# A change to a kernel

A Trainium2 kernel in Tile. Each change is traced through the code before it is run; then its result is given, and at the end why.

## The inputs

From the reference program:

~~~python
D_MODEL = 1024
BATCH = 1
SEQ = 2048
DEPTH = 1
CHUNK = 64
QBLOCK = 128
HEAD_DIM = 64
MIX_WIDTH = D_MODEL
A_HEADS = 4
A_WIDTH = A_HEADS * 2 * HEAD_DIM
B_HEADS = 8
B_WIDTH = B_HEADS * HEAD_DIM
IN_WIDTH = 6 * 512
D_FF = ((8 * D_MODEL // 3 + 255) // 256) * 256
PLE_DIM = 256
ROPE_THETA = 10000.0
LN_EPS = 1e-5
DEEPNORM_ALPHA = (2.0 * DEPTH) ** 0.25
DEEPNORM_BETA = (8.0 * DEPTH) ** -0.25
kernel_name = "hymba_diff_stickbreak_deepnorm_encoder"
_first_inputs = setup_inputs
_narrow_inputs = setup_inputs
~~~

The reference program's inputs, by name, type and shape:

~~~text
x: float32 [1, 2048, 1024]
p: float32 [1, 1, 2048, 256]
ln_emb_g: float32 [1024]
ln_emb_b: float32 [1024]
w_in: float32 [1, 1024, 3072]
lam_q1: float32 [1, 64]
lam_k1: float32 [1, 64]
lam_q2: float32 [1, 64]
lam_k2: float32 [1, 64]
subln_g: float32 [1, 128]
w_out: float32 [1, 1024, 1024]
ln1_g: float32 [1, 1024]
ln1_b: float32 [1, 1024]
w_ffn_gate: float32 [1, 1024, 2816]
w_ffn_up: float32 [1, 1024, 2816]
w_ffn_down: float32 [1, 2816, 1024]
ln2_g: float32 [1, 1024]
ln2_b: float32 [1, 1024]
w_ple_gate: float32 [1, 1024, 1024]
b_ple_gate: float32 [1, 1024]
w_ple_proj: float32 [1, 256, 1024]
ln3_g: float32 [1, 1024]
ln3_b: float32 [1, 1024]
~~~

## The kernel

This version passes the check below.

~~~python
import math
from contextlib import ExitStack
import numpy as np
import concourse.bass as bass
import concourse.tile as tile
from concourse import mybir
from concourse.masks import make_identity
F32 = mybir.dt.float32
F32R = mybir.dt.float32r
BF16 = mybir.dt.bfloat16
AF = mybir.ActivationFunctionType
ALU = mybir.AluOpType
AX = mybir.AxisListType
PSUM = bass.MemoryType.PSUM
DRAM = bass.MemoryType.DRAM
S = 2048
D = 1024
KT = D // 128
FF = 2816
NF = FF // 128
PLE = 256
TG = 512
NTG = S // TG
EPS = 1e-5
ALPHA = 2.0 ** 0.25
NEG = -1e30
LAM_INIT = 0.8 - 0.6 * math.exp(-0.3 * 0)
RS = 2.0 ** -11
PE = mybir.EngineType.PE
TAIL, GAP = 0.15, 4.0
LEADS = [(0.75, 3.0, (('b', 0, (0, 8), 1), ('a', (0, 1), (0, 4), 3), ('a', (2, 3), (0, 2), 1), ('a', (2, 3), (2, 4), 1))),
         (0.6, 3.0, (('b', 1, (0, 8), 1),)),
         (1.0, 5.0, (('a', (4, 5), (0, 4), 1), ('b', 2, (0, 4), 1))),
         (1.0, 5.0, (('b', 2, (4, 8), 1), ('a', (6, 7), (0, 4), 1))),
         (1.1, 3.0, (('b', 3, (0, 8), 1),))]
class Ring:
    def __init__(self, *pools):
        self.slots = [p for p, n in pools for _ in range(n)]
        self.sizes = dict((id(p), n) for p, n in pools)
        self.i = 0
    def tile(self, shape, dtype, name, tag):
        p = self.slots[self.i % len(self.slots)]
        self.i += 1
        return p.tile(shape, dtype, name=name, tag=tag, bufs=self.sizes[id(p)])
class Order:
    def __init__(self, tc):
        self.tc = tc
    def after(self, later, earlier):
        self.tc.add_manual_dep(later, earlier, mybir.DependencyInfo(
            mybir.DependencyClass.NoSync, mybir.DependencyReason.DATA), reason="Order")
    def traced(self, since):
        res = []
        for i in reversed(self.tc.nc.cur_bb.bb.instructions):
            if i.engine == PE:
                if i.name == since:
                    break
                res.append(i)
        return res
    def last(self):
        return next(i.name for i in reversed(self.tc.nc.cur_bb.bb.instructions) if i.engine == PE)
class Beside(Order):
    def __init__(self, tc, start, may):
        super().__init__(tc)
        self.start, self.may = start, may
        self.items, self.marks, self.kind = [], [], None
        self.end, self.pos, self.n = 0.0, 0.0, 0
    def lead(self, share, slack, items, cost=None, fresh=True):
        self.pos, self.items = self.end if fresh else min(self.pos, self.end), list(items)
        self.begin()
        self.share = share * (self.end - self.pos) / cost if cost else share
        self.pos -= self.share * slack
    def begin(self):
        while self.items and self.may(self.items[0]):
            item = self.items.pop(0)
            if item[0] != self.kind:
                self.kind = item[0]
                self.end += GAP
                if self.marks:
                    self.marks.append((self.end, self.marks[-1][1]))
            for c in self.start(*item[:3]):
                self.end += c * item[3]
                self.marks.append((self.end, self.last()))
    def fill(self, g):
        while True:
            self.begin()
            while self.n < len(self.marks) - 1 and self.marks[self.n + 1][0] <= self.pos:
                self.n += 1
            last = self.last()
            try:
                c = next(g)
            except StopIteration:
                return
            if self.marks and self.marks[self.n][0] <= self.pos:
                for i in self.traced(last):
                    self.after(i, self.marks[self.n][1])
            self.pos += self.share * c
class Tables(Order):
    def __init__(self, tc, scrap, src):
        super().__init__(tc)
        self.scrap, self.src = scrap, src
        self.func, self.gate, self.ops = None, None, []
    def run(self, func, **kw):
        act = self.tc.nc.scalar
        if func != self.func:
            g = act.activation(out=self.scrap, in_=self.src, func=func).ins
            for i in self.ops:
                self.after(g, i)
            self.func, self.gate, self.ops = func, g.name, []
        i = act.activation(func=func, **kw).ins
        self.after(i, self.gate)
        self.ops.append(i.name)
def trunk(tc, ctx, a, out):
    nc = tc.nc
    vec, act, pe, pool, sync = nc.vector, nc.scalar, nc.tensor, nc.gpsimd, nc.sync
    def f(t):
        return t.bitcast(F32)
    def pools(es, side="left"):
        return lambda n, bufs, **kw: es.enter_context(
            tc.tile_pool(name=n, bufs=bufs, reuse_waits="tile", side=side, **kw))
    const = ctx.enter_context(tc.tile_pool(name="const", bufs=1))
    dram = ctx.enter_context(tc.tile_pool(name="scratch", bufs=1, space=DRAM))
    h0_d = dram.tile([S, D], F32, name="h0_d")
    qA_d = dram.tile([8, 2, 64, S], F32, name="qA_d")
    kA_d = dram.tile([8, 2, 64, S], F32, name="kA_d")
    qB_d = dram.tile([8, 2, 64, S], F32, name="qB_d")
    kB_d = dram.tile([8, 2, 64, S], F32, name="kB_d")
    vA_d = dram.tile([S, 4, 2, 128], F32, name="vA_d")
    vB_d = dram.tile([S, 8, 2, 64], F32, name="vB_d")
    mix_d = dram.tile([KT, 128, S], F32, name="mix_d")
    hT_d = dram.tile([NTG - 1, KT, 128, 2, TG], F32, name="hT_d")
    ident = const.tile([128, 128], F32, name="ident")
    make_identity(nc, ident)
    identb = const.tile([128, 128], BF16, name="identb")
    vec.tensor_copy(identb, ident)
    maskA = const.tile([128, 64], BF16, name="maskA")
    pool.memset(maskA, 0.0)
    pool.memset(maskA[0:64], NEG)
    maskB = const.tile([128, 128], BF16, name="maskB")
    pool.memset(maskB, 0.0)
    pool.affine_select(out=maskB, in_=maskB, pattern=[[-1, 128]], base=-1, channel_multiplier=1,
                       compare_op=ALU.is_ge, fill=NEG)
    mhalf = const.tile([128, 4], F32, name="mhalf")
    pool.memset(mhalf, -0.5)
    epst = const.tile([128, 1], F32, name="epst")
    pool.memset(epst, EPS)
    ones = const.tile([128, 1], F32, name="ones")
    pool.memset(ones, 1.0)
    scrap = const.tile([128, 1], F32, name="scrap")
    pl = pools(ctx)
    rp, wpa, hp0 = pl("raw", 3), pl("wa", 5), pl("hT", 8)
    acc, gu, att, avp = (pl(n, b, space=PSUM) for n, b in (("acc", 2), ("gu", 2), ("att", 3), ("avp", 1)))
    four = Ring((acc, 2), (gu, 2))
    tables = Tables(tc, scrap, epst)
    def bank(p, shape, name):
        return p.tile(shape, F32, name=name, tag="bank")
    def mm3(ps, lh, ll, rh, rl, first, last):
        pe.matmul(ps, lh, rh, start=first, stop=False)
        pe.matmul(ps, lh, rl, start=False, stop=False)
        pe.matmul(ps, ll, rh, start=False, stop=last)
    def split(src, hi, lo, lo_eng=None, scale=None):
        if scale is None:
            act.activation(out=hi, in_=src, func=AF.Copy)
            (lo_eng or vec).tensor_tensor(out=lo, in0=src, in1=f(hi), op=ALU.subtract)
        else:
            act.activation(out=hi, in_=src, func=AF.Copy, scale=scale)
            (lo_eng or vec).scalar_tensor_tensor(out=lo, in0=src, scalar=scale, in1=f(hi),
                                                 op0=ALU.mult, op1=ALU.subtract)
    def load_gb(gp, *names):
        res = []
        for name in names:
            row = []
            for i in range(2):
                t = gp.tile([128, 512], F32, name="gb", tag="gb")
                sync.dma_start(out=t, in_=a[name][:, 512 * i:512 * i + 512].to_broadcast([128, 512]))
                row.append(t)
            res.append(row)
        return res
    hs = [slice(0, 512), slice(512, 1024)]
    def layer_norm(sp, src, dst, g, b):
        st = sp.tile([128, 2, 6], F32, name="st", tag="st")
        for j in range(2):
            vec.bn_stats(out=st[:, j], in_=src[:, hs[j]])
        mv = sp.tile([128, 2], F32, name="mv", tag="mv")
        vec.bn_aggr(out=mv, in_=st)
        rstd = sp.tile([128, 2], F32, name="rstd", tag="rstd")
        vec.tensor_scalar(out=rstd[:, 1:2], in0=mv[:, 1:2], scalar1=EPS, scalar2=None, op0=ALU.add)
        pool.tensor_tensor(out=rstd[:, 0:1], in0=rstd[:, 1:2], in1=mhalf[:, 0:1], op=ALU.pow)
        for j in range(2):
            vec.scalar_tensor_tensor(out=src[:, hs[j]], in0=src[:, hs[j]], scalar=mv[:, 0:1], in1=g[j],
                                     op0=ALU.subtract, op1=ALU.mult)
        for j in range(2):
            vec.scalar_tensor_tensor(out=dst[:, hs[j]], in0=src[:, hs[j]], scalar=rstd[:, 0:1], in1=b[j],
                                     op0=ALU.mult, op1=ALU.add)
    def to_T(hp, src_tiles, res):
        for k in range(KT):
            ps = bank(att, [128, TG], "ps")
            for j in (3, 0, 1, 2):
                pe.transpose(ps[:, 128 * j:128 * j + 128], src_tiles[j][:, 128 * k:128 * k + 128], ident)
            t = hp.tile([128, 2, TG], F32R, name="hT", tag="hT")
            split(ps, t[:, 0], t[:, 1])
            res.append(t)
            yield 0.44
    def load_w(wp, src, tag="w"):
        n = list(src.shape[1:])
        raw = rp.tile([128] + n, F32, name="raw", tag="raw")
        sync.dma_start(out=raw, in_=src)
        w = wp.tile([128, 2] + n, F32R, name="w", tag=tag)
        split(raw, w[:, 0], w[:, 1], lo_eng=pool)
        return w
    def drain(g):
        for _ in g:
            pass
    def merge(*streams):
        drain(merged(*streams))
    def merged(*streams):
        st = [[x[0], float(x[1]), 0.0, x[2] if len(x) > 2 else 0.0] for x in streams]
        while st:
            s = min(st, key=lambda s: s[3] + (1 - s[3]) * s[2] / s[1])
            try:
                cost = next(s[0])
                s[2] += cost
                yield cost
            except StopIteration:
                st.remove(s)
    def w_cols(wp, w0, n, tag="w"):
        if n == 512:
            return [load_w(wp, a["w_in"][128 * k:128 * k + 128, w0:w0 + n], tag) for k in range(KT)]
        ws = [load_w(wp, a["w_in"][256 * k:256 * k + 256, w0:w0 + n].rearrange("(r p) c -> p r c", p=128), tag)
              for k in range(KT // 2)]
        return [w[:, :, r] for w in ws for r in range(2)]
    def project(c, hT, tg, wp, op, pp, js=None, ws=None):
        c0 = tg * TG
        if c in (0, 1):
            cs = op.tile([128, 2, TG], F32, name="cs", tag="cs", bufs=1)
            sync.dma_start(out=cs[:, 0], in_=a["cos"][:, c0:c0 + TG])
            sync.dma_start(out=cs[:, 1], in_=a["sin"][:, c0:c0 + TG])
            dst = qA_d if c == 0 else kA_d
            for j in js:
                ws = ws or w_cols(wp, 512 * c + 256 * j, 256)
                ps = []
                for hf in range(2):
                    p_ = bank(pp, [128, TG], "pj")
                    m0 = 128 * hf
                    for k in range(KT):
                        mm3(p_, ws[k][:, 0, m0:m0 + 128], ws[k][:, 1, m0:m0 + 128],
                            hT[k][:, 0], hT[k][:, 1], k == 0, k == KT - 1)
                        yield 0.65
                    ps.append(p_)
                t = [op.tile([128, 2, TG], F32, name=f"rt{i}", tag="hl") for i in range(2)]
                for i in range(2):
                    vec.tensor_tensor(out=t[i][:, 0], in0=ps[i], in1=cs[:, i], op=ALU.mult)
                    vec.tensor_tensor(out=t[1 - i][:, 1], in0=ps[i], in1=cs[:, 1 - i], op=ALU.mult)
                pool.tensor_tensor(out=t[0][:, 0], in0=t[0][:, 0], in1=t[1][:, 0], op=ALU.subtract)
                pool.tensor_tensor(out=t[0][:, 1], in0=t[0][:, 1], in1=t[1][:, 1], op=ALU.add)
                for hf in range(2):
                    hl = op.tile([128, 2, TG], F32R, name="hl", tag="hl")
                    split(t[0][:, hf], hl[:, 0], hl[:, 1], scale=0.125 if c == 0 else None)
                    for s in range(2):
                        sync.dma_start(out=dst[4 * j:4 * j + 4, s, 32 * hf:32 * hf + 32, c0:c0 + TG],
                                       in_=f(hl[:, s]))
            return
        if c in (3, 4):
            dst = qB_d if c == 3 else kB_d
            for j in range(2):
                ws = w_cols(wp, 512 * c + 256 * j, 256)
                for m in range(2 * j, 2 * j + 2):
                    p_ = bank(pp, [128, TG], "pj")
                    m0 = 128 * (m % 2)
                    for k in range(KT):
                        mm3(p_, ws[k][:, 0, m0:m0 + 128], ws[k][:, 1, m0:m0 + 128],
                            hT[k][:, 0], hT[k][:, 1], k == 0, k == KT - 1)
                        yield 0.65
                    hl = op.tile([128, 2, TG], F32R, name="hl", tag="hl")
                    split(p_, hl[:, 0], hl[:, 1], scale=0.125 if c == 3 else None)
                    for s in range(2):
                        sync.dma_start(out=dst[2 * m:2 * m + 2, s, :, c0:c0 + TG], in_=f(hl[:, s]))
            return
        nh, hd, dst, n = (4, 128, vA_d, 512) if c == 2 else (4, 64, vB_d, 256)
        for i in range(512 // n):
            if n == 256:
                ws = w_cols(wp, 512 * c + n * i, n)
            for j in range(4):
                p_ = bank(pp, [128, n], "pj")
                t0 = 128 * j
                for k in range(KT):
                    mm3(p_, hT[k][:, 0, t0:t0 + 128], hT[k][:, 1, t0:t0 + 128],
                        ws[k][:, 0], ws[k][:, 1], k == 0, k == KT - 1)
                    yield 0.65 * n / 512
                hl = op.tile([128, nh, 2, hd], F32R, name="hl", tag="hl")
                split(p_.rearrange("p (h e) -> p h e", h=nh), hl[:, :, 0], hl[:, :, 1])
                sync.dma_start(out=dst[c0 + t0:c0 + t0 + 128, 4 * i:4 * i + 4], in_=f(hl))
    def stage_embed(hp, op):
        with ExitStack() as es:
            pl = pools(es, "right")
            xp, sp, gp, w1, w4 = (pl(n, b) for n, b in (("e_x", 4), ("e_s", 4), ("e_g", 4),
                                                            ("e_w", 8), ("e_w4", 4)))
            gb = []
            def load_x(tg, j):
                ht = xp.tile([128, D], F32, name="ht", tag="ht")
                r0 = tg * TG + j * 128
                sync.dma_start(out=ht, in_=a["x"][r0:r0 + 128])
                return ht
            def embed(tg, j, ht):
                layer_norm(sp, ht, ht, *gb)
                r0 = tg * TG + j * 128
                sync.dma_start(out=h0_d[r0:r0 + 128], in_=ht)
                return ht
            wres = {}
            def weights(c):
                if c not in wres:
                    wres[c] = w_cols(w1 if c == 2 else w4, 512 * c, 512 if c == 2 else 256, f"w{c}")
                return wres[c]
            def chunks(tg, hT, cs):
                for c in cs:
                    yield from project(c, hT, tg, None, op, four, (0,), weights(c))
            def spill(tg, hT):
                for k in range(KT):
                    sync.dma_start(out=hT_d[tg - 1, k], in_=f(hT[k]))
            def turn(tg, hT):
                tiles = [embed(tg, j, load_x(tg, j)) for j in range(4)]
                yield from to_T(hp, tiles, hT)
                if tg:
                    spill(tg, hT)
            def turn_first(tg, hT):
                hT.extend(hp.tile([128, 2, TG], F32R, name="hT", tag="hT") for _ in range(KT))
                xs = [load_x(tg, 0)]
                gb.extend(load_gb(gp, "ln_emb_g", "ln_emb_b"))
                for j in range(4):
                    if j + 1 < 4:
                        xs.append(load_x(tg, j + 1))
                    ht = embed(tg, j, xs[j])
                    if j == 0:
                        weights(2)
                    for i in range(2):
                        ps = bank(att, [128, 4, 128], "ps")
                        for k in range(4):
                            pe.transpose(ps[:, k], ht[:, 512 * i + 128 * k:512 * i + 128 * k + 128], ident)
                        for k in range(4):
                            t = hT[4 * i + k][:, :, 128 * j:128 * j + 128]
                            split(ps[:, k], t[:, 0], t[:, 1])
                spill(tg, hT)
            hT = []
            turn_first(NTG - 1, hT)
            for tg in range(NTG - 1, -1, -1):
                drain(chunks(tg, hT, (2,)))
                nxt = []
                if tg:
                    merge((chunks(tg, hT, (0, 1)), 20.8), (turn(tg - 1, nxt), 3.5))
                    hT = nxt
                else:
                    drain(chunks(tg, hT, (0, 1)))
            return hT
    QG = 256
    def group_a(qgs, heads, st, kp, ep, e1p, wp, sp, sc, tp):
        for h in range(*heads):
            for qg in qgs:
                box = []
                gens = [(scores_a(h, qg, box, kp, ep, e1p, sp, sc), 4 * (qg * 2 + 1.5) * 128 * 2 / 2400 + 0.2)]
                if st["sums"]:
                    gens.append(st["sums"])
                if st["tail"]:
                    gens.append((tail_a(*st["tail"], sp, tp), 1.0, TAIL))
                yield from merged(*gens)
                st["tail"], st["next"] = st["next"], []
                st["sums"] = (sums_a(h, qg, box, st["next"], kp, wp, sp, tp), (qg + 1) * 1.07, 0.25)
        if st["ends"]():
            yield from merged(st["sums"], (tail_a(*st["tail"], sp, tp), 1.0, TAIL))
            yield from tail_a(*st["next"], sp, tp)
            st.update(sums=None, tail=None, next=None)
    def scores_a(h, qg, box, kp, ep, e1p, sp, sc):
        q0 = qg * QG
        nk = [q0 + 128, q0 + 256]
        parts = range(0, nk[1], 512)
        es_, ls = {}, {}
        for m in (1, 0):
            qt = kp.tile([128, 2, QG], F32R, name="qt", tag="qt", bufs=4)
            for r in range(2):
                sync.dma_start(out=f(qt[64 * r:64 * r + 64]),
                               in_=qA_d[2 * h + m, :, :, q0:q0 + QG].rearrange("s d t -> d s t"))
            mx = []
            for t in range(2):
                es_[m, t] = [(e1p if m else ep)() for _ in range(0, nk[t], 1024)]
                mx.append(sp.tile([128, 4], F32, name="mx", tag="mx"))
            for i, k0 in enumerate(parts):
                kt = kp.tile([128, 512], F32R, name="kt", tag="kt", bufs=4)
                sync.dma_start(out=f(kt), in_=kA_d[2 * h + m, :, :, k0:k0 + 512].rearrange("s d t -> (s d) t"))
                for t in range(2):
                    w = min(512, nk[t] - k0)
                    diag = k0 + w == nk[t]
                    ps = bank(sc, [128, 512], "ps")
                    ks, qs = kt[:, :w], slice(128 * t, 128 * t + 128)
                    pe.matmul(ps[:, :w], qt[:, 0, qs], ks, start=True, stop=False)
                    pe.matmul(ps[:, :w], qt[:, 1, qs], ks, start=False, stop=not diag)
                    if diag:
                        pe.matmul(ps[:, w - 64:w], identb, maskA, start=False, stop=True)
                    e0 = k0 % 1024
                    vec.tensor_scalar(out=es_[m, t][k0 // 1024][:, e0:e0 + w], in0=ps[:, :w], scalar1=-1.0,
                                      scalar2=mx[t][:, i - 1:i] if i else 3.0e38, op0=ALU.mult, op1=ALU.min,
                                      accum_out=mx[t][:, i:i + 1])
                    yield w * 2 / 2400
            for t in range(2):
                l = sp.tile([128, 3], F32, name="l", tag="l")
                for i, e in enumerate(es_[m, t]):
                    e = e[:, :min(nk[t] - 1024 * i, 1024)]
                    tables.run(AF.Exp, out=e, in_=e, scale=-1.0, bias=mx[t][:, len(parts) - 1:len(parts)],
                               accum_out=l[:, i:i + 1])
                if len(es_[m, t]) > 1:
                    vec.tensor_tensor(out=l[:, 2:3], in0=l[:, 0:1], in1=l[:, 1:2], op=ALU.add)
                    l = l[:, 2:3]
                ls[m, t] = l[:, 0:1]
        l0s = sp.tile([128, 2], F32, name="l0s", tag="l0s")
        for t in range(2):
            r = sp.tile([128, 1], F32, name="r", tag="r")
            vec.reciprocal(out=r, in_=ls[1, t])
            vec.scalar_tensor_tensor(out=r, in0=ls[0, t], scalar=neglam, in1=r, op0=ALU.mult, op1=ALU.mult)
            vec.tensor_scalar(out=l0s[:, t:t + 1], in0=ls[0, t], scalar1=RS, scalar2=None, op0=ALU.mult)
            for i, (e0, e1) in enumerate(zip(es_[0, t], es_[1, t])):
                ks = slice(0, min(nk[t] - 1024 * i, 1024))
                vec.scalar_tensor_tensor(out=e0[:, ks], in0=e1[:, ks], scalar=r, in1=e0[:, ks],
                                         op0=ALU.mult, op1=ALU.add)
        box.extend((es_[0, 0], es_[0, 1], l0s))
    def sums_a(h, qg, box, tail, kp, wp, sp, tp):
        q0 = qg * QG
        ws, l0s = box[:2], box[2]
        av = bank(avp, [128, QG], "av")
        last = q0 // 128 + 1
        def turned(i):
            ps = bank(tp, [128, 2, QG], "pt")
            wt = wp.tile([128, 2, 2, QG], F32R, name="wt", tag="wt", bufs=2)
            for u in range(2):
                for j in range(2):
                    if i + u <= q0 // 128 + j:
                        k = i + u
                        pe.transpose(ps[:, u, 128 * j:128 * j + 128],
                                     ws[j][k // 8][:, 128 * (k % 8):128 * (k % 8) + 128], ident)
            if i + 1 < last:
                split(ps, wt[:, 0], wt[:, 1])
            else:
                split(ps[:, 0], wt[:, 0, 0], wt[:, 1, 0])
                split(ps[:, 1, 128:], wt[:, 0, 1, 128:], wt[:, 1, 1, 128:])
            return wt
        wts = [turned(0)]
        yield 0.43
        for i in range(0, last + 1, 2):
            if i % 4 == 0:
                vt = kp.tile([128, 4, 2, 128], F32R, name="vt", tag="vt", bufs=2)
                sync.dma_start(out=f(vt), in_=vA_d[128 * i:128 * i + 512, h].rearrange("(t p) s e -> p t s e", p=128))
            if i + 2 <= last:
                wts.append(turned(i + 2))
            wt = wts.pop(0)
            for u in range(2):
                c0 = 128 if i + u == last else 0
                mm3(av[:, c0:], vt[:, (i + u) % 4, 0], vt[:, (i + u) % 4, 1],
                    wt[:, 0, u, c0:], wt[:, 1, u, c0:], i + u == 0, i + u == last)
            yield 1.07 if i + 2 <= last else 0.64
        y = sp.tile([128, QG], F32, name="y", tag="y", bufs=2)
        act.activation(out=y, in_=av, func=AF.Copy)
        sq = sp.tile([128, QG], F32, name="sq", tag="sq", bufs=1)
        act.activation(out=sq, in_=av, func=AF.Square, scale=RS)
        tail.extend((h, q0, y, sq, l0s))
    def tail_a(h, q0, y, sq, l0s, sp, tp):
        ss = bank(tp, [128, 2], "ss")
        for t in range(2):
            pe.matmul(ss[:, t:t + 1], sq[:, 128 * t:128 * t + 128], ones, start=True, stop=True)
        le = sp.tile([128, 2], F32, name="le", tag="le", bufs=2)
        vec.scalar_tensor_tensor(out=le, in0=l0s, scalar=EPS, in1=l0s, op0=ALU.mult, op1=ALU.mult)
        den = sp.tile([128, 2], F32, name="den", tag="den", bufs=2)
        vec.scalar_tensor_tensor(out=den, in0=ss, scalar=1.0 / 128.0, in1=le, op0=ALU.mult, op1=ALU.add)
        rst = sp.tile([128, 2], F32, name="rst", tag="rst", bufs=2)
        pool.tensor_tensor(out=rst, in0=den, in1=mhalf[:, 0:2], op=ALU.pow)
        yield 0.5
        rb = bank(tp, [128, QG], "rb")
        for t in range(2):
            pe.transpose(rb[:, 128 * t:128 * t + 128], rst[:, t:t + 1].to_broadcast([128, 128]), ident)
        vec.scalar_tensor_tensor(out=y, in0=y, scalar=gs2, in1=rb, op0=ALU.mult, op1=ALU.mult)
        sync.dma_start(out=mix_d[h, :, q0:q0 + QG], in_=y)
        yield 0.4
    rot = [0]
    def group_b(tg, heads, ep, oms, sp, kp, wp, op, sc, tp):
        q0 = tg * TG
        blocks = [(h, c, sub) for h in range(*heads) for c in range(tg, -1, -1) for sub in range(2)]
        st = {}
        def scores(blk, u):
            h, c, sub = blk
            if sub == 0 and u == 0:
                if c == tg:
                    qt = kp.tile([128, 2, TG], F32R, name="qt", tag="qt", bufs=2)
                    for r in range(2):
                        sync.dma_start(out=f(qt[64 * r:64 * r + 64]),
                                       in_=qB_d[h, :, :, q0:q0 + TG].rearrange("s d t -> d s t"))
                    cy = sp.tile([128, 4], F32, name="cy", tag="cy") if tg else None
                    st["q"] = qt, cy
                kt = kp.tile([128, 512], F32R, name="kt", tag="kt", bufs=2)
                sync.dma_start(out=f(kt), in_=kB_d[h, :, :, 512 * c:512 * c + 512].rearrange("s d t -> (s d) t"))
                vt = kp.tile([128, 4, 2, 64], F32R, name="vt", tag="vt", bufs=3)
                sync.dma_start(out=f(vt), in_=vB_d[512 * c:512 * c + 512, h].rearrange("(t p) s e -> p t s e", p=128))
                st["k"] = kt, vt
            qt, cy = st["q"]
            kt, vt = st["k"]
            if u == 0:
                st[blk] = [], vt
            t = 2 * sub + u
            diag = c == tg
            w = 128 * (t + 1) if diag else 512
            ps = bank(sc, [128, 512], "ps")
            pe.matmul(ps[:, :w], qt[:, 0, 128 * t:128 * t + 128], kt[:, :w], start=True, stop=False)
            pe.matmul(ps[:, :w], qt[:, 1, 128 * t:128 * t + 128], kt[:, :w], start=False, stop=not diag)
            if diag:
                pe.matmul(ps[:, w - 128:w], identb, maskB, start=False, stop=True)
            om = oms[rot[0] % len(oms)]
            rot[0] += 1
            be = ep.tile([128, 512], F32, name="be", tag="be", bufs=6)
            pr = ep.tile([128, 513], F32, name="pr", tag="pr", bufs=2)
            tables.run(AF.Sigmoid, out=om[:, 512 - w:512], in_=ps[:, :w], scale=-1.0)
            tables.run(AF.Sigmoid, out=be[:, :w], in_=ps[:, :w])
            rev = om[:, 512:511 - w if w < 512 else None:-1]
            vec.tensor_tensor_scan(out=pr[:, w::-1], data0=rev, data1=rev,
                                   initial=1.0 if diag else cy[:, t:t + 1], op0=ALU.mult, op1=ALU.bypass)
            if c:
                vec.tensor_copy(out=cy[:, t:t + 1], in_=pr[:, 0:1])
            pool.tensor_tensor(out=be[:, :w], in0=be[:, :w], in1=pr[:, 1:w + 1], op=ALU.mult)
            st[blk][0].append(be)
            return w * 2 / 2400
        def turned(blk, p):
            h, c, sub = blk
            ws, vt = st[blk]
            pt = bank(tp, [128, 2, 256], "pt")
            wt = wp.tile([128, 2, 2, 256], F32R, name="wt", tag="wt")
            cut = c == tg and p == sub
            for u in range(2):
                for j in range(u if cut else 0, 2):
                    i = 2 * p + u
                    pe.transpose(pt[:, u, 128 * j:128 * j + 128], ws[j][:, 128 * i:128 * i + 128], ident)
            if cut:
                split(pt[:, 0], wt[:, 0, 0], wt[:, 1, 0])
                split(pt[:, 1, 128:], wt[:, 0, 1, 128:], wt[:, 1, 1, 128:])
            else:
                split(pt, wt[:, 0], wt[:, 1])
            return wt, cut
        def sums(blk, p, wt, cut):
            h, c, sub = blk
            vt = st[blk][1]
            if c == tg and sub == 0 and p == 0:
                st["av"] = bank(avp, [128, TG], "av")
            av = st["av"]
            for u in range(2):
                i = 2 * p + u
                c0 = 128 if cut and u else 0
                o = av[:, 256 * sub + c0:256 * sub + 256]
                vs = vt[:, i].rearrange("p s e -> p (s e)")
                pe.matmul(o, vs, wt[:, 0, u, c0:], start=c == tg and sub == 0 and i == 0, stop=False)
                pe.matmul(o, vs, wt[:, 1, u, c0:], start=False, stop=c == 0 and sub == 1 and i == pairs(blk) * 2 - 1)
        def pairs(blk):
            return blk[2] + 1 if blk[1] == tg else 2
        def finish(h):
            av = st["av"]
            y = op.tile([64, TG], F32, name="yb", tag="y")
            act.activation(out=y, in_=av[64:128], func=AF.Copy)
            vec.tensor_tensor(out=y, in0=av[0:64], in1=y, op=ALU.add)
            r0 = 64 * (h % 2)
            sync.dma_start(out=mix_d[4 + h // 2, r0:r0 + 64, q0:q0 + TG], in_=y)
        steps = [(blk, p) for blk in blocks for p in range(pairs(blk))]
        after = dict(zip(blocks, blocks[1:]))
        yield scores(blocks[0], 0)
        yield scores(blocks[0], 1)
        yield scores(blocks[1], 0)
        wt = turned(*steps[0])
        yield 0.44
        for n, (blk, p) in enumerate(steps):
            first, last = p == 0, p == pairs(blk) - 1
            nb = after.get(blk)
            if first and nb:
                yield scores(nb, 1)
            if last and nb and nb in after:
                yield scores(after[nb], 0)
            nx = turned(*steps[n + 1]) if n + 1 < len(steps) else None
            sums(blk, p, *wt)
            wt = nx
            yield 0.87
            if last and blk[1] == 0 and blk[2] == 1:
                finish(blk[0])
    def b_pools(es, name):
        pl = pools(es, "right")
        kp, ep, wp, sp, op, cp = (pl(name + n, b) for n, b in
                                  (("k", 2), ("e", 1), ("w", 2), ("s", 3), ("o", 1), ("c", 1)))
        oms = []
        for i in range(2):
            om = cp.tile([128, 513], F32, name=f"om{i}")
            pool.memset(om[:, 512:513], 1.0)
            oms.append(om)
        return lambda tg, heads, sc, tp: group_b(tg, heads, ep, oms, sp, kp, wp, op, sc, tp)
    def a_pools(es, name, n, ends, *more):
        pl = pools(es, "right")
        kp, ep, wp, sp = pl(name + "k", 2), pl(name + "e", n), pl(name + "w", 2), pl(name + "s", 6)
        turn = [0]
        def e0():
            turn[0] += 1
            p, tag = ((ep, "e"), more[0])[turn[0] % 2]
            return p.tile([128, 1024], F32, name="e0", tag=tag)
        def e1():
            return more[1][0].tile([128, 1024], F32, name="e1", tag=more[1][1])
        st = dict(sums=None, tail=None, next=None, ends=ends)
        return lambda qgs, heads, sc, tp: group_a(qgs, heads, st, kp, e0, e1, wp, sp, sc, tp)
    wps, accs = [Ring((wpa, 5))], [acc]
    def load_mix(tg):
        ts = []
        for k in range(KT):
            raw = rp.tile([128, TG], F32, name="mraw", tag="raw")
            sync.dma_start(out=raw, in_=mix_d[k, :, tg * TG:tg * TG + TG])
            t = (hx if tg and k < 4 else hp0).tile([128, 2, TG], F32R, name="mT", tag="hT")
            split(raw, t[:, 0], t[:, 1], lo_eng=pool)
            ts.append(t)
        return lambda k, j, s: ts[k][:, s, 128 * j:128 * j + 128]
    def turn_rows(src, ts):
        for i in range(2):
            ps = bank(att, [128, 4, 128], "ps")
            for k in range(4):
                pe.transpose(ps[:, k], src[:, 512 * i + 128 * k:512 * i + 128 * k + 128], ident)
            t = (hp0 if len(ts) < 4 else hx).tile([128, 2, 4, 128], F32R, name="rT", tag="hT")
            split(ps, t[:, 0], t[:, 1])
            ts.append(t)
    def rows(ts):
        return lambda k, j, s: ts[2 * j + k // 4][:, s, k % 4]
    def w_tile(name, k, fh):
        return load_w(wps[0], a[name][128 * k:128 * k + 128, hs[fh]])
    def summed(x, ws, j):
        ps = bank(accs[0], [128, 512], "acc")
        n = len(ws)
        for i, w in enumerate(ws):
            mm3(ps, x(i, j, 0), x(i, j, 1), w[:, 0], w[:, 1], i == 0, i == n - 1)
            yield 0.65
        return ps
    def wide(x, name, fh, use):
        ps = [bank(four, [128, 512], "acc") for _ in range(4)]
        for k in range(KT):
            w = w_tile(name, k, fh)
            for j in range(4):
                mm3(ps[j], x(k, j, 0), x(k, j, 1), w[:, 0], w[:, 1], k == 0, k == KT - 1)
                if k == KT - 1:
                    use(j, ps[j])
            yield 2.6
    def done(g):
        try:
            while True:
                next(g)
        except StopIteration as e:
            return e.value
    def add_to(s, ps, first):
        if first:
            vec.scalar_tensor_tensor(out=s, in0=s, scalar=ALPHA, in1=ps, op0=ALU.mult, op1=ALU.add)
        else:
            vec.tensor_tensor(out=s, in0=s, in1=ps, op=ALU.add)
    def load_h0(tg):
        ht = []
        for j in range(4):
            t = tk.tile([128, D], F32, name="tok", tag="tok")
            r0 = tg * TG + 128 * j
            sync.dma_start(out=t, in_=h0_d[r0:r0 + 128])
            ht.append(t)
        return ht
    def out_proj(ht, x):
        for fh in range(2):
            yield from wide(x, "w_out", fh, lambda j, ps: add_to(ht[j][:, hs[fh]], ps, True))
    def normed(ht, name, then):
        g, b = load_gb(gp, name + "_g", name + "_b")
        for j in range(4):
            layer_norm(sp, ht[j], ht[j], g, b)
            then(j)
    def norm1(h1, hT):
        normed(h1, "ln1", lambda j: None)
        yield from to_T(hp0, h1, hT)
    def gate_up(m, hT):
        pss = []
        for name in ("w_ffn_gate", "w_ffn_up"):
            ps = bank(gu, [128, TG], "gu")
            for kh in range(2):
                raw = w1.tile([128, 4, 128], F32, name="w1r", tag="w1r", bufs=2)
                sync.dma_start(out=raw, in_=a[name][m, :, 4 * kh:4 * kh + 4])
                w = w1.tile([128, 2, 4, 128], F32R, name="w1", tag="w1")
                split(raw, w[:, 0], w[:, 1], lo_eng=pool)
                for k in range(4):
                    kk = 4 * kh + k
                    mm3(ps, w[:, 0, k], w[:, 1, k], hT[kk][:, 0], hT[kk][:, 1], kk == 0, kk == KT - 1)
                    yield 0.65
            pss.append(ps)
        sg = op.tile([128, TG], F32, name="sg", tag="sg")
        act.activation(out=sg, in_=pss[0], func=AF.Tanh, scale=0.5)
        vec.scalar_tensor_tensor(out=sg, in0=sg, scalar=1.0, in1=pss[0], op0=ALU.add, op1=ALU.mult)
        vec.scalar_tensor_tensor(out=sg, in0=sg, scalar=0.5, in1=pss[1], op0=ALU.mult, op1=ALU.mult)
        ft = fp.tile([128, 2, TG], F32R, name="ft", tag="ft")
        split(sg, ft[:, 0], ft[:, 1])
        return ft
    def ffn(h1, hT, cuts):
        fts = {}
        end = cuts[-1]
        for m0, m1 in zip(cuts, cuts[1:]):
            for m in range(m0, min(m1 + 1, end)):
                if m not in fts:
                    fts[m] = yield from gate_up(m, hT)
            def down(ws, fh, j):
                ps = yield from summed(lambda i, j, s: fts[m0 + i][:, s, 128 * j:128 * j + 128], ws, j)
                add_to(h1[j][:, hs[fh]], ps, m0 == 0)
            if m1 < NF:
                for fh in range(2):
                    ws = [w_tile("w_ffn_down", m, fh) for m in range(m0, m1)]
                    for j in range(4):
                        yield from down(ws, fh, j)
            else:
                ws = [[w_tile("w_ffn_down", m, fh) for m in range(m0, m1)] for fh in range(2)]
                for j in range(4):
                    for fh in range(2):
                        yield from down(ws[fh], fh, j)
    def load_p(tg, tp, tag):
        ts = []
        for k in range(2):
            raw = rp.tile([128, TG], F32, name="praw", tag="raw")
            sync.dma_start(out=raw, in_=a["pT"][128 * k:128 * k + 128, tg * TG:tg * TG + TG])
            t = tp.tile([128, 2, TG], F32R, name="pT", tag=tag)
            split(raw, t[:, 0], t[:, 1], scale=0.5)
            ts.append(t)
        return lambda k, j, s: ts[k][:, s, 128 * j:128 * j + 128]
    def store(tg, ht, j):
        r0 = tg * TG + 128 * j
        sync.dma_start(out=out[r0:r0 + 128], in_=ht[j])
    def gate(g, bias, ps):
        vec.tensor_tensor(out=g, in0=bias, in1=ps, op=ALU.add)
        act.activation(out=g, in_=g, func=AF.Tanh, scale=0.5)
    def gated(h, g, e):
        vec.scalar_tensor_tensor(out=g, in0=g, scalar=1.0, in1=e, op0=ALU.add, op1=ALU.mult)
        add_to(h, g, True)
    def ple(tg, h2, x, px):
        bg, = load_gb(gp, "b_ple_gate")
        for fh in range(2):
            gt = [fp.tile([128, 2, 512], F32, name="gt", tag="ft") for _ in range(2)]
            gs = [gt[j // 2][:, j % 2] for j in range(4)]
            yield from wide(x, "w_ple_gate", fh, lambda j, ps: gate(gs[j], bg[fh], ps))
            ws = [w_tile("w_ple_proj", k, fh) for k in range(2)]
            for j in range(4):
                gated(h2[j][:, hs[fh]], gs[j], (yield from summed(px, ws, j)))
        normed(h2, "ln3", lambda j: store(tg, h2, j))
    def last(tg, h2, px, gx):
        h2T = []
        es_ = [tk.tile([128, D], F32, name="e", tag="tok") for _ in range(4)]
        for fh in range(2):
            ws = [w_tile("w_ple_proj", k, fh) for k in range(2)]
            for j in range(4):
                act.activation(out=es_[j][:, hs[fh]], in_=done(summed(px, ws, j)), func=AF.Copy)
        normed(h2, "ln2", lambda j: turn_rows(h2[j], h2T))
        bg, = load_gb(gx, "b_ple_gate")
        ws = [[w_tile("w_ple_gate", k, fh) for k in range(KT)] for fh in range(2)]
        def gates(j):
            gt = fp.tile([128, D], F32, name="gt", tag="ft")
            for fh in range(2):
                gate(gt[:, hs[fh]], bg[fh], done(summed(rows(h2T), ws[fh], j)))
                gated(h2[j][:, hs[fh]], gt[:, hs[fh]], es_[j][:, hs[fh]])
        g, b = load_gb(gp, "ln3_g", "ln3_b")
        for j in range(4):
            gates(j)
            layer_norm(sp, h2[j], h2[j], g, b)
            store(tg, h2, j)
    late, es = ExitStack(), ctx.enter_context(ExitStack())
    pl = pools(late)
    wpb, op, hpb = pl("wb", 2), pl("p_o", 4), pl("p_h", 4)
    wp = Ring((wpa, 5), (wpb, 2))
    hT = stage_embed(Ring((hp0, 8), (hpb, 4)), op)
    neglam = const.tile([128, 1], F32, name="neglam")
    gs2 = const.tile([128, 1], F32, name="gs2")
    with tc.tile_pool(name="lamp", bufs=1) as lp:
        lam = lp.tile([128, 4, 64], F32, name="lam")
        for j, n in enumerate(("lam_q1", "lam_k1", "lam_q2", "lam_k2")):
            sync.dma_start(out=lam[:, j], in_=a[n].to_broadcast([128, 64]))
        pr = lp.tile([128, 2, 64], F32, name="pr")
        vec.tensor_tensor(out=pr, in0=lam[:, 0:4:2], in1=lam[:, 1:4:2], op=ALU.mult)
        sm = lp.tile([128, 2], F32, name="sm")
        vec.tensor_reduce(out=sm, in_=pr, axis=AX.X, op=ALU.add)
        ee = lp.tile([128, 2], F32, name="ee")
        act.activation(out=ee, in_=sm, func=AF.Exp)
        vec.tensor_tensor(out=neglam, in0=ee[:, 1:2], in1=ee[:, 0:1], op=ALU.subtract)
        vec.tensor_scalar(out=neglam, in0=neglam, scalar1=-LAM_INIT, scalar2=None, op0=ALU.add)
        gcol = lp.tile([128, 1], F32, name="gcol")
        sync.dma_start(out=gcol, in_=a["subln_g"])
        vec.tensor_scalar(out=gs2, in0=gcol, scalar1=(1.0 - LAM_INIT) * RS, scalar2=None, op0=ALU.mult)
    pl = pools(es, "right")
    hx, tk, gp, sp = pl("d_h", 4), pl("d_t", 8), pl("d_g", 4), pl("d_s", 2)
    def load_hT(tg):
        res = []
        for k in range(KT):
            t = (hp0 if tg == 2 else hx if k < 4 else hpb).tile([128, 2, TG], F32R, name="hTq", tag="hT")
            sync.dma_start(out=f(t), in_=hT_d[tg - 1, k])
            res.append(t)
        return res
    ready = set()
    def units(tg, hT, cs=((0, 1), (3,), (4,), (5,)), pp=acc):
        for c in cs:
            for n in c:
                yield from project(n, hT, tg, wp, op, pp, (1,))
            ready.add((tg, c))
    drain(units(0, hT, ((3,), (4,), (5,), (0, 1)), four))
    kind, kes, use, tps = None, ExitStack(), None, gu
    def start(g, tg, heads):
        nonlocal kind, kes, use
        if g != kind:
            kes.close()
            kes, kind = ExitStack(), g
            use = a_pools(kes, "a", 3 if tps is gu else 4, lambda: not beside.items or beside.items[0][0] != "a", (tk, "tok"), (tk, "tok") if tps is gu else (hx, "hT")) if g == "a" else b_pools(kes, "b")
        return use(tg, heads, att, tps)
    def may(item):
        g, tg, heads = item[:3]
        if g == "a":
            return heads[1] <= 2 or all((qg // 2, (0, 1)) in ready for qg in tg)
        return (tg, (5,)) in ready
    def transition(tg, h2, h1, hT):
        h2T = []
        x = load_mix(tg + 1)
        h1.extend(load_h0(tg + 1))
        normed(h2, "ln2", lambda j: turn_rows(h2[j], h2T))
        yield 3.5
        yield from out_proj(h1, x)
        px = load_p(tg, fp, "ft")
        yield from norm1(h1, hT)
        yield from ple(tg, h2, rows(h2T), px)
    beside = Beside(tc, start, may)
    beside.lead(*LEADS[0])
    beside.fill(units(1, load_hT(1)))
    beside.fill(units(2, load_hT(2)))
    assert not beside.items
    tps = att
    hT3 = load_hT(3)
    x, h1, hT = load_mix(0), load_h0(0), []
    drain(out_proj(h1, x))
    drain(norm1(h1, hT))
    beside.lead(*LEADS[1], fresh=False)
    beside.fill(units(3, hT3))
    late.close()
    pl = pools(es)
    fp, w1, op = pl("d_f", 4), pl("d_w1", 4), pl("d_o", 2)
    cuts = (0, 3, 6, 9, 12, 15, 18, 20, NF)
    for tg in range(NTG - 1):
        beside.lead(*LEADS[2 + tg], cost=343.2, fresh=tg > 0)
        beside.fill(ffn(h1, hT, cuts))
        h2, h1, hT = h1, [], []
        drain(transition(tg, h2, h1, hT))
    kes.close()
    gx = pools(es, "right")("d_gx", 2)
    wps[0] = Ring((wpa, 5), (pools(es, "right")("d_wx", 11), 11))
    accs[0] = Ring((acc, 2), (att, 3))
    px = load_p(NTG - 1, hx, "hT")
    drain(ffn(h1, hT, (0, 3, 6, 9, 12, 15, 18, NF)))
    last(NTG - 1, h1, px, gx)
_ORDER = ["x", "pT", "ln_emb_g", "ln_emb_b", "w_in", "cos", "sin", "lam_q1", "lam_k1", "lam_q2", "lam_k2",
          "subln_g", "w_out", "ln1_g", "ln1_b", "w_ffn_gate", "w_ffn_up", "w_ffn_down", "ln2_g", "ln2_b",
          "w_ple_gate", "b_ple_gate", "w_ple_proj", "ln3_g", "ln3_b"]
def layout(inputs):
    i = {k: np.asarray(v) for k, v in inputs.items()}
    o = {"x": i["x"][0], "pT": i["p"][0, 0].T}
    for n in ("ln_emb_g", "ln_emb_b"):
        o[n] = i[n].reshape(1, D)
    for n in ("lam_q1", "lam_k1", "lam_q2", "lam_k2", "ln1_g", "ln1_b", "ln2_g", "ln2_b", "b_ple_gate",
              "ln3_g", "ln3_b"):
        o[n] = i[n]
    o["subln_g"] = i["subln_g"].reshape(128, 1)
    w = i["w_in"][0]
    parts = []
    for c in range(6):
        p = w[:, 512 * c:512 * c + 512]
        if c < 2:
            p = p.reshape(D, 2, 4, 2, 32).transpose(0, 1, 3, 2, 4).reshape(D, 512)
        parts.append(p)
    o["w_in"] = np.concatenate(parts, axis=1)
    inv = (np.float32(1) / (10000.0 ** (np.arange(0, 64, 2) / 64)).astype(np.float32)).astype(np.float32)
    ang = inv[:, None] * np.arange(S, dtype=np.float32)[None, :]
    o["cos"] = np.tile(np.cos(ang), (4, 1))
    o["sin"] = np.tile(np.sin(ang), (4, 1))
    for n in ("w_out", "w_ffn_down", "w_ple_gate", "w_ple_proj"):
        o[n] = i[n][0]
    for n in ("w_ffn_gate", "w_ffn_up"):
        o[n] = i[n][0].reshape(KT, 128, NF, 128).transpose(2, 1, 0, 3)
    return {k: np.ascontiguousarray(o[k]) for k in _ORDER}
def kernel(**inputs):
    import concourse.bacc as bacc
    from concourse.bass_utils import run_bass_kernel_spmd
    nc = bacc.Bacc("TRN2", target_bir_lowering=False, num_devices=1)
    lay = layout(inputs)
    arrays, aps = {}, {}
    for name, v in lay.items():
        arrays[f"in_{name}_dram"] = v
        aps[name] = nc.dram_tensor(f"in_{name}_dram", v.shape, mybir.dt.from_np(v.dtype), kind="ExternalInput").ap()
    out = nc.dram_tensor("out_0_dram", (S, D), F32, kind="ExternalOutput").ap()
    with tile.TileContext(nc, schedule_with_timeline_sim=True) as tc, ExitStack() as ctx:
        trunk(tc, ctx, aps, out)
    r = run_bass_kernel_spmd(nc, [arrays], core_ids=[0])
    return r.results[0]["out_0_dram"].reshape(1, S, D)
~~~

## The check

Each version is built for the chip and then run in the instruction-level simulator with its race detector on. The run must end, and the outputs must be finite and agree with the reference within bounds. A version can fail by a data race, a semaphore race, a deadlock, NaN or inf, wrong values, a read of memory that it has not written, or a refusal by the build. The simulator fills memory that was never written with NaN and refuses most reads of bytes that still belong to an earlier tile. Tile gives a tile its slot at its first write; tiles of one tag take their slots in the order in which the code first writes them, while other ready work may be reordered; a deadlock over slots is found when the kernel is built. The race detector takes semaphore waits and drains, with what follows from them, as order. Queue order serves between TensorE's matmuls and transposes, except in the row-tile case below; on another engine it does not order a compute instruction's write after an earlier compute instruction's read, whatever the distance. It also counts as data races, when nothing orders them, two engines on one PSUM bank and 32-partition quadrant, reads included; two matmuls from different row tiles of one tiling mode into one bank and quadrant; and two Pool instructions in which different Q7 cores both read or both write the same 16 partitions, the cores being counted from each operand's start partition. A wait on an engine's compute instruction covers its earlier compute instructions. Most reads of SBUF or PSUM bytes last written under another tensor's name are refused, padding included.

## Change 1, to the kernel above

~~~diff
--- before.py
+++ after.py
@@ -27,7 +27,7 @@
 LAM_INIT = 0.8 - 0.6 * math.exp(-0.3 * 0)
 RS = 2.0 ** -11
 PE = mybir.EngineType.PE
-TAIL, GAP = 0.15, 4.0
+KEEP, QD, TAIL, GAP = 3, 0, 0.15, 4.0
 LEADS = [(0.75, 3.0, (('b', 0, (0, 8), 1), ('a', (0, 1), (0, 4), 3), ('a', (2, 3), (0, 2), 1), ('a', (2, 3), (2, 4), 1))),
          (0.6, 3.0, (('b', 1, (0, 8), 1),)),
          (1.0, 5.0, (('a', (4, 5), (0, 4), 1), ('b', 2, (0, 4), 1))),
@@ -352,38 +352,58 @@
             return hT
     QG = 256
     def group_a(qgs, heads, st, kp, ep, e1p, wp, sp, sc, tp):
+        kept = st["kept"]
+        def keep(what, load):
+            if qgs[-1] > KEEP:
+                return load()
+            if (qgs, what) not in kept:
+                kept[qgs, what] = load()
+            return kept[qgs, what]
         for h in range(*heads):
             for qg in qgs:
                 box = []
-                gens = [(scores_a(h, qg, box, kp, ep, e1p, sp, sc), 4 * (qg * 2 + 1.5) * 128 * 2 / 2400 + 0.2)]
+                gens = [(scores_a(h, qg, box, kp, ep, e1p, sp, sc, keep), 4 * (qg * 2 + 1.5) * 128 * 2 / 2400 + 0.2)]
                 if st["sums"]:
                     gens.append(st["sums"])
                 if st["tail"]:
                     gens.append((tail_a(*st["tail"], sp, tp), 1.0, TAIL))
                 yield from merged(*gens)
                 st["tail"], st["next"] = st["next"], []
-                st["sums"] = (sums_a(h, qg, box, st["next"], kp, wp, sp, tp), (qg + 1) * 1.07, 0.25)
+                st["sums"] = (sums_a(h, qg, box, st["next"], kp, wp, sp, tp, keep), (qg + 1) * 1.07, 0.25)
         if st["ends"]():
             yield from merged(st["sums"], (tail_a(*st["tail"], sp, tp), 1.0, TAIL))
             yield from tail_a(*st["next"], sp, tp)
             st.update(sums=None, tail=None, next=None)
-    def scores_a(h, qg, box, kp, ep, e1p, sp, sc):
+    def key_tile(kp, h, m, k0):
+        kt = kp.tile([128, 512], F32R, name="kt", tag="kt", bufs=4)
+        sync.dma_start(out=f(kt), in_=kA_d[2 * h + m, :, :, k0:k0 + 512].rearrange("s d t -> (s d) t"))
+        return kt
+    def value_tile(kp, h, i):
+        vt = kp.tile([128, 4, 2, 128], F32R, name="vt", tag="vt", bufs=2)
+        sync.dma_start(out=f(vt), in_=vA_d[128 * i:128 * i + 512, h].rearrange("(t p) s e -> p t s e", p=128))
+        return vt
+    def query_tile(kp, src, n):
+        qt = kp.tile([128, 2, n], F32R, name="qt", tag="qt", bufs=4 if n == QG else 2)
+        if QD:
+            src = src.rearrange("s d t -> d s t")
+            sync.dma_start(out=f(qt).rearrange("(r d) s t -> r d s t", r=2), in_=src.unsqueeze(0).to_broadcast([2, 64, 2, n]))
+        else:
+          for r in range(2):
+            sync.dma_start(out=f(qt[64 * r:64 * r + 64]), in_=src.rearrange("s d t -> d s t"))
+        return qt
+    def scores_a(h, qg, box, kp, ep, e1p, sp, sc, keep):
         q0 = qg * QG
         nk = [q0 + 128, q0 + 256]
         parts = range(0, nk[1], 512)
         es_, ls = {}, {}
         for m in (1, 0):
-            qt = kp.tile([128, 2, QG], F32R, name="qt", tag="qt", bufs=4)
-            for r in range(2):
-                sync.dma_start(out=f(qt[64 * r:64 * r + 64]),
-                               in_=qA_d[2 * h + m, :, :, q0:q0 + QG].rearrange("s d t -> d s t"))
+            qt = query_tile(kp, qA_d[2 * h + m, :, :, q0:q0 + QG], QG)
             mx = []
             for t in range(2):
                 es_[m, t] = [(e1p if m else ep)() for _ in range(0, nk[t], 1024)]
                 mx.append(sp.tile([128, 4], F32, name="mx", tag="mx"))
             for i, k0 in enumerate(parts):
-                kt = kp.tile([128, 512], F32R, name="kt", tag="kt", bufs=4)
-                sync.dma_start(out=f(kt), in_=kA_d[2 * h + m, :, :, k0:k0 + 512].rearrange("s d t -> (s d) t"))
+                kt = keep(("k", h, m, k0), lambda: key_tile(kp, h, m, k0))
                 for t in range(2):
                     w = min(512, nk[t] - k0)
                     diag = k0 + w == nk[t]
@@ -419,7 +439,7 @@
                 vec.scalar_tensor_tensor(out=e0[:, ks], in0=e1[:, ks], scalar=r, in1=e0[:, ks],
                                          op0=ALU.mult, op1=ALU.add)
         box.extend((es_[0, 0], es_[0, 1], l0s))
-    def sums_a(h, qg, box, tail, kp, wp, sp, tp):
+    def sums_a(h, qg, box, tail, kp, wp, sp, tp, keep):
         q0 = qg * QG
         ws, l0s = box[:2], box[2]
         av = bank(avp, [128, QG], "av")
@@ -443,8 +463,7 @@
         yield 0.43
         for i in range(0, last + 1, 2):
             if i % 4 == 0:
-                vt = kp.tile([128, 4, 2, 128], F32R, name="vt", tag="vt", bufs=2)
-                sync.dma_start(out=f(vt), in_=vA_d[128 * i:128 * i + 512, h].rearrange("(t p) s e -> p t s e", p=128))
+                vt = keep(("v", h, i), lambda: value_tile(kp, h, i))
             if i + 2 <= last:
                 wts.append(turned(i + 2))
             wt = wts.pop(0)
@@ -484,10 +503,7 @@
             h, c, sub = blk
             if sub == 0 and u == 0:
                 if c == tg:
-                    qt = kp.tile([128, 2, TG], F32R, name="qt", tag="qt", bufs=2)
-                    for r in range(2):
-                        sync.dma_start(out=f(qt[64 * r:64 * r + 64]),
-                                       in_=qB_d[h, :, :, q0:q0 + TG].rearrange("s d t -> d s t"))
+                    qt = query_tile(kp, qB_d[h, :, :, q0:q0 + TG], TG)
                     cy = sp.tile([128, 4], F32, name="cy", tag="cy") if tg else None
                     st["q"] = qt, cy
                 kt = kp.tile([128, 512], F32R, name="kt", tag="kt", bufs=2)
@@ -599,7 +615,7 @@
             return p.tile([128, 1024], F32, name="e0", tag=tag)
         def e1():
             return more[1][0].tile([128, 1024], F32, name="e1", tag=more[1][1])
-        st = dict(sums=None, tail=None, next=None, ends=ends)
+        st = dict(kept={}, sums=None, tail=None, next=None, ends=ends)
         return lambda qgs, heads, sc, tp: group_a(qgs, heads, st, kp, e0, e1, wp, sp, sc, tp)
     wps, accs = [Ring((wpa, 5))], [acc]
     def load_mix(tg):
~~~

### Trace

1. The diff in order.
 - Constants: `KEEP, QD, TAIL, GAP = 3, 0, 0.15, 4.0` adds two globals.
 - `group_a`: adds `keep(what, load)` over the dict `st["kept"]`, and passes it to `scores_a` and `sums_a`.
 - New helpers `key_tile` (tag "kt", bufs 4, [128,512]), `value_tile` (tag "vt", bufs 2, [128,4,2,128]) and `query_tile` (tag "qt", bufs 4 or 2).
 - `scores_a`: query load through the helper, key load through `keep`.
 - `sums_a`: value load through `keep`.
 - `group_b`: query load through `query_tile`.
 - `a_pools`: `st` gains `kept={}`. No PSUM tile or explicit semaphore is altered.

2. Constants. `KEEP` and `QD` are module globals and no local in `trunk` rebinds them. `TAIL` and `GAP` keep their values, so merge order and lead pacing are unaltered.

3. `keep`. `qgs` arrives as the tuple from `LEADS`, such as `(0, 1)`, so `(qgs, what)` is hashable. `qgs[-1] > KEEP` is false for (0,1) and (2,3), and true for (4,5) and (6,7), which load afresh each time. The lambda is called inside `keep` at once, so the loop variables `k0`, `m` and `i` have their current values.

4. Key tiles for (0,1). For qg 0, `nk` = [128,256] and `parts` = {0}. For qg 1, `nk` = [384,512] and `parts` = {0}. Head 0 makes k(0,1,0) and k(0,0,0) at qg 0 and finds both at qg 1. `key_tile` always loads 512 columns, so the width of 512 needed at qg 1 is written. Two of four slots are held per head; head 1 takes the other two, and head 2 takes those of head 0, whose last readers are already traced.

5. Key tiles for (2,3). For qg 2, `nk` = [640,768] and `parts` = {0,512}. For qg 3, `nk` = [896,1024], with the same parts. First writes for head h run (m=1,k0=0), (1,512), (0,0), (0,512): exactly four tiles on four slots. Could a fifth be first written before a kept one is finished with? qg 3 allocates none. The fifth is (h+1,1,0), in the scores of the next head, after qg 3 of head h has been traced whole. It takes the slot of (h,1,0), whose last reads are the qg 3, m=1 matmuls. The count fits exactly, and each reuse waits only on earlier code.

6. The boundary of (0,1) to (2,3): the last keys of head 3 at qg 1 are read before the scores of head 0 at qg 2 are traced. The keys carry `qgs`, so an old (0,1) entry cannot be returned for k0=0 in (2,3). Heads (0,2) and (2,4) of (2,3) have distinct h, so no stale entry is hit there either.

7. Value tiles. For qg 0, `last` = 1 and i is 0. For qg 1, `last` = 3 and i is 0, 2, so only i=0 loads: one tile per head. For qg 2, `last` = 5, loads at i=0 and 4. For qg 3, `last` = 7, loads at i=0 and 4. Thus v(h,0) and v(h,4) fill both slots and are reused at qg 3. The sums lag by one scores call: sums(h,3) is merged with scores(h+1,2). Does sums(h+1,2) overtake it? `merged` exhausts every stream before `st["sums"]` is replaced, so v(h+1,0) is first written after all reads of v(h,0). v(h+1,4) likewise follows the reads of v(h,4). No third tile appears while two are still needed.

8. A lagging generator crossing groups: sums(3,1) of (0,1) is made with the `keep` of that call and runs inside the next group's `merged`. Its closure still has `qgs` = (0,1) and finds v(3,0), made by sums(3,0). The next new tile is from sums(0,2), later. This holds.

9. Deadlock over slots. The key DMA of head h+1 waits for the qg 3 matmuls. Those need `qt`, `kt` and score banks, all from earlier code. The manual dependencies put projection or FFN matmuls behind `marks[self.n][1]`, and those of `Tables` put activations behind earlier ones, in each case an instruction already traced, so every edge points backward. `value_tile` at h+1 waits on the `mm3` calls of sums(h,3), which need `wt` and `ws` written earlier. Longer holding cuts prefetch but closes no cycle.

10. Is kept data current? k0=0 and k0=512 cover tokens 0–1023 of `kA_d`. Heads 0–1 come from `stage_embed`. Heads 2–3 for tokens 512–1023 come from `units(1, ...)`, and `may` requires `(1, (0, 1))` in `ready` before heads (2,4) start. Heads 2–3 for tokens 0–511 come from the `units(0, ...)` drain. `vA_d` is complete from the embedding. Nothing rewrites those cells afterwards, so a kept copy equals a reload.

11. Pool lifetime. `kept` is created in `a_pools` with `kp`, and a change of kind calls `kes.close()` and builds a new `st`. The `ends` branch updates only sums, tail and next, and the group then has no pending reader. No entry outlives its pool in use.

12. `query_tile`. `QD` is 0, so the `unsqueeze`/broadcast branch never runs. The two-space `for` under `else:` parses, and `return qt` lies outside it. For A, `src` is [2,64,256] and n == QG gives bufs 4; for B, n = 512 gives bufs 2, both as before. Both partition halves 0–63 and 64–127 are written under `qt` before the matmuls. Shapes, dtypes and the issuing queue match the removed lines, and SBUF totals do not grow.

13. Hazards on reuse. DMA into a recycled `kt` or `vt` slot must follow PE reads. The Trainium skill, "DMA: Bandwidth & Descriptors", says semaphore waits happen on the issuing sequencer before dispatch; the tile accesses are ordinary tracked ones, so the new tile's write waits for all readers, the qg 3 ones included. A second reading needs no new DMA wait beyond the first tile write already tracked.

14. Weighing: no fault was found. The riskiest new access is the qg 3 read of v(h,0) with only two "vt" slots; it is closed by `keep` returning both v(h,0) and v(h,4), so no third allocation intervenes, and by `merged` exhausting sums(h,3) before the next sums begin. The forecast is a pass.

Verdict before the run: it passes the check (chance of passing: 93 in 100).

### Result

The version passed the check.

## Why change 1 passed

A near version deadlocked:

~~~text
DeadlockException: Deadlock detected!
Tile gb_15108 (needed by I-15109, InstDMACopy from kernel.py::174) is waiting for a slot of tag 'gb' (without tag= or offset=, a tile's tag is its name) of pool 'd_g' (bufs=4); all of that tag's slots are held by gb_7235, gb_7237, gb_7239, gb_7241.
Tile kt_3732 (needed by I-3733, InstDMACopy from kernel.py::379) is waiting for a slot of tag 'kt' (without tag= or offset=, a tile's tag is its name) of pool 'ak' (bufs=4); all of that tag's slots are held by kt_3405, kt_3429, kt_3538, kt_3579.
[cut]
~~~

From that version to this one:

~~~diff
--- before.py
+++ after.py
@@ -357,7 +357,7 @@
             if qgs[-1] > KEEP:
                 return load()
-            if what not in kept:
-                kept[what] = load()
-            return kept[what]
+            if (qgs, what) not in kept:
+                kept[qgs, what] = load()
+            return kept[qgs, what]
         for h in range(*heads):
             for qg in qgs:
~~~

The place where this could most easily break is the move from item `('a', (0, 1), (0, 4), 3)` to `('a', (2, 3), (0, 2), 1)`. Both run in one `a_pools` with one `kept`, since `start` renews it only when the kind changes. Both ask for `("k", h, m, 0)` with h = 0 and 1.

The line `if (qgs, what) not in kept:` gives the second item tiles of its own. A tile's readers then lie within one head of one item: two "kt" tiles for (0,1), and four for (2,3), exactly the four slots.

The near version tested only `what`. The first keys of heads 0 and 1 (two m each, four tiles) were then read again in item (2,3). The Tile rule is that a tile keeps its slot until all its accessors are done; the message shows the slots still held. Head 2 of item (0,1) needed a fifth slot before those later reads, and "kt" tiles are first written in code order. This fits the message: `kt_3732` waits while `kt_3405`, `kt_3429`, `kt_3538` and `kt_3579` hold all of "kt" in pool 'ak'. Matching those ids to heads 0 and 1 is likely, not printed.

The `gb_15108` line is likely a later wait behind the same stall. The near version gave no program, so nothing reached a chip.

The trace in hindsight. The forecast was right. Step 6 decided it: "The keys carry `qgs`, so an old (0,1) entry cannot be returned for k0=0 in (2,3)". It treated this as a matter of stale entries and did not say that a hit would hold four slots through heads 2 and 3. Steps 5 and 7 supply the rest, and their counts recompute: four "kt" tiles per head for (2,3), and two "vt" tiles for i = 0 and 4. Step 14 ranked the "vt" reuse riskiest; the near run names "kt". The pass settles the slot doubts of steps 5, 7 and 9 for the build. No step rested on left-out lines.

To carry over. When a change caches tiles of a rotating tag across loop trips, list every later item that can hit the same key, and at each first write of that tag count the earlier tiles whose last read is still to come in the code; where the count, with the new tile, exceeds `bufs`, check whether those last reads wait for the new tile or for work behind it: if they all do, the build deadlocks, while other ready work may be reordered.
